# A change to a kernel

A Trainium2 kernel in Tile. Each change is traced through the code before it is run; then its result is given, and at the end why.

## The inputs

From the reference program:

~~~python
D_MODEL = 2048
BATCH = 1
SEQ = 256
DEPTH = 1
CTX_LEN = 256
GRID_W = 64
HEAD_DIM = 64
N_Q_HEADS = D_MODEL // (2 * HEAD_DIM)
N_KV_HEADS = N_Q_HEADS // 4
ATTN_WIDTH = N_Q_HEADS * HEAD_DIM
KV_WIDTH = N_KV_HEADS * HEAD_DIM
POOL_WINDOWS = (2, 4, 8, 16)
POOL_GROUPS = len(POOL_WINDOWS)
POOL_WIDTH = D_MODEL - ATTN_WIDTH
POOL_GROUP_DIM = POOL_WIDTH // POOL_GROUPS
MIX_WIDTH = ATTN_WIDTH + POOL_WIDTH
IN_WIDTH = ATTN_WIDTH + 2 * KV_WIDTH + POOL_WIDTH
D_FF = 4 * D_MODEL
WINDOW = 128
BLOCK = 128
ROPE_BASE = 10000.0
N_MOD = 6
EPS = 1e-6
NEG_INF = -1e30
HEAD_DIM_2 = 128
N_HEADS = 4
BRANCH_WIDTH = N_HEADS * HEAD_DIM_2
N_BRANCHES = 4
DIFF_DIM = HEAD_DIM_2 // 2
IDX_HEADS = 16
IDX_DIM = 64
TOPK_MAX = 256
DILATED_CONFIGS = ((128, 1), (512, 4), (2048, 16))
N_BUCKETS = 32
MAX_DISTANCE = 2048
BLOCK_Q = 128
RMS_EPS = 1e-6
N_BIAS_HEADS = 3 * N_HEADS
QKV_COLS = 3 * BRANCH_WIDTH
IN_OFFSETS = tuple(int(o) for o in np.cumsum(IN_SIZES)[:-1])
def setup_inputs(seed=0):
    out = dict(first_inputs(seed))
    for name, value in second_inputs(seed + 1).items():
        if name != "x":
            out[name + "_2"] = value
    return out
def setup_inputs(seed=0):
    import zlib
    import numpy as np
    out = dict(_drawn_inputs(seed))
    spreads = {}
    factors = {'ctx': 2.785,
     'norm_attn_w': 8.0,
     'norm_mlp_w': 4.705,
     'attn_sink': 8.0,
     'diff_lq1_2': 200.0,
     'diff_lk1_2': 6.645,
     'diff_lq2_2': 45.368,
     'diff_lk2_2': 14.811,
     'diff_subln_w_2': 4.587}
    for name, (base, spread) in spreads.items():
        noise = np.random.default_rng([zlib.crc32(name.encode()), seed]).standard_normal(out[name].shape)
        drawn = base * np.exp(spread * noise) if base else spread * noise
        out[name] = jnp.asarray(drawn.astype(out[name].dtype))
    for name, factor in factors.items():
        out[name] = (out[name] * factor).astype(out[name].dtype)
    return out
~~~

## The kernel

This version passes the check below. Parts that the changes do not touch are left out, as marked.

~~~python
from collections import deque
from contextlib import ExitStack
import concourse.bass as bass
import concourse.tile as tile
from concourse import mybir
from concourse._compat import with_exitstack
FP32 = mybir.dt.float32
F32R = mybir.dt.float32r
AF = mybir.ActivationFunctionType
OP = mybir.AluOpType
AX = mybir.AxisListType
PSUM = bass.MemoryType.PSUM
# ... lines 13 to 28 left out
def two_blocks_kernel(ctx: ExitStack, tc: tile.TileContext, I, out: bass.AP):
    nc = tc.nc
    ctx.enter_context(tc.manual_schedule())
    V, S, G, PE = nc.vector, nc.scalar, nc.gpsimd, nc.tensor
    const = ctx.enter_context(tc.tile_pool(name="const", bufs=1))
    raw_p = ctx.enter_context(tc.tile_pool(name="raw", bufs=RAW))
    w_p = ctx.enter_context(tc.tile_pool(name="w", bufs=5))
# ... lines 36 to 38 left out
    ps_p = ctx.enter_context(tc.tile_pool(name="ps", bufs=1, space=PSUM))
    banks = {"acc": 4, "ada": 1, "b": 3}
    def bank(shape, name="bk", tag="b"):
        return ps_p.tile(shape, FP32, tag=tag, name=name, bufs=banks[tag])
    def xtile(tag, dt=F32R, shape=(128, 4, 256)):
        return xr.tile(list(shape), dt, tag=tag, name="x" + tag)
    def act(out_, in_, func=AF.Copy, **kw):
        S.activation(out=out_, in_=in_, func=func, **kw)
    def sub_lo(lo, full, hi):
        V.tensor_tensor(out=lo, in0=full, in1=hi.bitcast(FP32), op=OP.subtract)
    def bc(ap, shape):
        return ap.to_broadcast(shape)
    hp, lp, cq = deque(), deque(), deque()
    ctx_on = [False]
    def step(q):
        while q:
# ... lines 55 to 61 left out
    def beside(w):
        due[0] += w
        while due[0] >= 1:
            due[0] -= 1
            step(lp)
    def tick():
        if not step(hp) and ctx_on[0]:
            step(cq)
        beside(lp_rate[0])
    def drain(q):
        while step(q):
# ... lines 73 to 75 left out
    AHEAD = 3
# ... lines 77 to 86 left out
            w_units.append((i, h))
        return i
    def add_direct(kind, key, k, src):
        i = len(items)
        items.append((kind, key, k, src))
        units.append((i, 0))
        return i
    def issue():
        i = state["issued"]
        if i >= len(items):
            return
        if items[i][1] is None:
            raws[i] = ahead_of(i)
            state["issued"] += 1
            return issue()
        if i < extra["until"] and extra["live"] < RAW_EXTRA:
            extra["live"] += 1
            from_extra.add(i)
            r = extra["pool"].tile([128, 2048], FP32, tag="raw", name="raw", bufs=RAW_EXTRA)
        elif extra["main"] < RAW:
            extra["main"] += 1
            r = raw_p.tile([128, 2048], FP32, tag="raw", name="raw")
        else:
            return
        state["issued"] += 1
        it = items[i]
        if i in with_issue:
            with_issue.pop(i)()
        if it[0] == "w":
            _, parts, kt, n = it
            v = r[:, 0:kt * n].rearrange("p (k n) -> p k n", k=kt)
            for src, c0, c1 in parts:
                nc.sync.dma_start(v[:, :, c0:c1], src.rearrange("(k p) n -> p k n", p=128))
            raws[i] = v
        elif it[0] == "ak":
            raws[i] = r[:, 0:4 * it[3].shape[1]].rearrange("p (k n) -> p k n", k=4)
            nc.sync.dma_start(raws[i], it[3].rearrange("(k p) n -> p k n", p=128))
        else:
            raws[i] = r.rearrange("p (k n) -> p k n", k=4)
            nc.sync.dma_start(r, it[3])
    def prep():
        if state["up"] >= len(units):
            return
        i, h = units[state["up"]]
        state["up"] += 1
        it = items[i]
        while i not in raws:
            issue()
        r = raws[i]
        if it[0] == "w":
            _, parts, kt, n = it
            kh = kt // 2
            wh = w_p.tile([128, kh, n], F32R, tag="wh", name="wh")
            wl = w_p.tile([128, kh, n], F32R, tag="wl", name="wl")
            src = r[h] if parts is None else r[:, h * kh:(h + 1) * kh, :]
            act(wh, src)
            sub_lo(wl, src, wh)
            wtiles[i, h] = (wh, wl)
            state["uw"] += 1
            done = h == 1
        elif it[0] == "av":
            _, key, k, _ = it
            rf = r.rearrange("p k n -> p (k n)")
            c = cst[:, k, 0:1]
            if not g_part:
                g_part.append(extra["pool"].tile([128, 2048], FP32, tag="raw", name="g_part", bufs=RAW_EXTRA))
                V.tensor_scalar(g_part[0], rf, c, None, op0=OP.mult)
            else:
                for h_ in range(2):
                    s_ = slice(1024 * h_, 1024 * h_ + 1024)
                    V.scalar_tensor_tensor(out=g_part[0][:, s_], in0=rf[:, s_], scalar=c, in1=g_part[0][:, s_],
                                           op0=OP.mult, op1=OP.add)
            done = True
        else:
            kind, key, k, _ = it
            n_k = 4 if kind == "ak" else FILL if key == ("g", 5) else 16
            n = r.shape[2]
            if k == 0:
                accs[key] = bank([128, n], "adab", "ada")
            for j in range(4):
# ... lines 167 to 173 stand in the diff
        if done:
            raws.pop(i)
            if it[1] is None:
                return
            extra["live" if i in from_extra else "main"] -= 1
            issue()
    w_used = [0]
    def next_kind():
        return items[units[state["up"]][0]][0] if state["up"] < len(units) else None
    def ahead(n=AHEAD):
        while n and state["uw"] < min(w_used[0] + AHEAD, len(w_units)) and not (
                state["hold"] is not None and state["up"] >= state["hold"] and next_kind() != "w"):
            prep()
            n -= 1
    def take(i, h, n=AHEAD):
        w_used[0] += 1
        while (i, h) not in wtiles:
            prep()
        ahead(n)
        return wtiles.pop((i, h))
    def mm3(acc, xs, wh, wl, first, last):
        hi, lo = xs
        PE.matmul(out=acc, lhsT=hi, rhs=wh, start=first, stop=False)
        PE.matmul(out=acc, lhsT=hi, rhs=wl, start=False, stop=False)
        PE.matmul(out=acc, lhsT=lo, rhs=wh, start=False, stop=last)
    def use_item(i, k0, klast, pairs, ticks=True):
        kt = items[i][2]
        kh = kt // 2
        for h in range(2):
            wh, wl = take(i, h)
            for j in range(kh):
                k = k0 + h * kh + j
                for acc, lhs in pairs:
                    mm3(acc, lhs(k), wh[:, j], wl[:, j], k == 0, k == klast)
            if ticks:
                tick()
    def new_acc(n=512):
        return bank([128, n], "acc", "acc")
    def block(idx, lhs, n=512):
        a = [new_acc(n) for _ in range(2)]
        pairs = [(a[t], (lambda k, t=t: lhs(k, t))) for t in range(2)]
        k = 0
        total = sum(items[i][2] for i in idx)
        for i in idx:
            use_item(i, k, total - 1, pairs)
            k += items[i][2]
        return a
    def pair(order, lhs, before=None):
        acc = [[new_acc() for _ in range(2)] for _ in range(2)]
        n = max(g for _, g, _ in order)
        for e, g, i in order:
            if before:
                before(g)
            use_item(i, 4 * g, 4 * n + 3, [(acc[e][t], (lambda k, t=t: lhs(k, t))) for t in range(2)])
        return acc
    def lhs_of(hi, lo):
        def f(k, t):
            s = slice(t * 128, (t + 1) * 128)
            return hi[k // 4][:, k % 4, s], lo[k // 4][:, k % 4, s]
        return f
    def w_block(w, r0, c0, kts=16, n=512):
        return [add_w("w", [(w[r0 + 512 * g:r0 + 512 * (g + 1), c0:c0 + n], 0, n)], 4, n) for g in range(kts // 4)]
    w_ada, w_in, w_out = I["w_ada"][0], I["w_in"][0], I["w_out"][0]
    w_up, w_down = I["w_mlp_up"][0], I["w_mlp_down"][0]
    w_in2, w_out2 = I["w_in_2"][0], I["w_out_2"][0]
    w_br = I["w_branch_2"][0]
    COLS = {"q0": 0, "q1": 512, "kv": 1024, "u0": 1536, "u1": 2048}
    win_blk = {}
    GROUPS = ((0, 2), (2, 2), (4, 4), (8, 4), (12, 4))
    LAST = len(GROUPS) - 1
    def ada_k(chunk, g, k):
        k0, n = GROUPS[g]
        c = chunk * D + k0 * 128
        add_direct("ak", ("col", chunk, g), k, w_ada[512 * k:512 * (k + 1), c:c + n * 128])
    ada_q, KINDS = deque(), []
    for key, chunk in (("g", 2), ("mod", 4), ("mod", 3)):
        for k in range(16):
            ada_q.append(((key, chunk), k, w_ada[128 * k:128 * (k + 1), chunk * D:(chunk + 1) * D]))
    def ada_n(n):
        for _ in range(n):
# ... lines 254 to 260 left out
    for g, (k0, n) in enumerate(GROUPS):
        nxt = [(c, g + 1, k) for c in range(2) for k in range(4)] if g < LAST else []
        for nm in IN_ORDER[g]:
            win_blk[nm, g] = add_w("w", [(w_in[128 * k0:128 * (k0 + n), COLS[nm]:COLS[nm] + 512], 0, 512)], n, 512)
            for _ in range(2):
# ... lines 266 to 282 left out
    up_blk, down_blk, fill_unit = {}, {}, []
# ... lines 284 to 291 left out
    for c in range(4):
        for n in range(4):
            up_blk[c, n] = []
            for e, g in BOTH if c + n == 0 else [] if c == 0 and n == 1 else [(0, g) for g in range(4)]:
                up_blk[c, n].append((e, g, wtile(w_up, 512 * g, c * 2048 + (n + e) * 512)))
# ... lines 297 to 308 left out
    for nm, c0, nb in (("dsa", DSA0, 3), ("sm", 0, 0), ("idx", IDXQ0, 2), ("fox", FOX0, 3), ("diff", DIFF0, 3),
# ... lines 310 to 329 left out
    b1 = b1_stack.enter_context(tc.tile_pool(name="b1", bufs=2, reuse_waits="tile"))
# ... lines 331 to 333 left out
    crows = b1.tile([32, 128], FP32, name="crows", bufs=1)
    rows_of(crows, 0, "c", 16)
    rows_of(crows, 16, "c_ctx", 16)
    extra.update(pool=b1, until=up_blk[1, 0][0][2])
    for _ in range(2):
# ... lines 339 to 349 left out
    c1 = b1.tile([128, C1_N], FP32, name="c1", bufs=1)
    vrows = b1.tile([72, 128], FP32, name="vrows", bufs=1)
    brows = b1.tile([96, 128], FP32, name="brows", bufs=1)
# ... lines 353 to 361 left out
    for _ in range(RAW + RAW_EXTRA - 2):
        issue()
    sink = b1.tile([128, 8, 2, 2], FP32, name="sink", bufs=1)
    a = I["attn_sink"]
    sink1 = b1.tile([128, 16], FP32, name="sink1", bufs=1)
    G.dma_start(sink1, bass.AP(tensor=a.tensor, offset=a.offset, ap=[[0, 128], [1, 16]]))
    gb = {}
    def gate_bias(chunk):
        gb[chunk] = b1.tile([128, 512], FP32, tag="gb", name="gb", bufs=1)
# ... lines 371 to 379 left out
    warm = b1.tile([128, 1], FP32, name="warm", bufs=1)
# ... lines 381 to 383 left out
    sg = b1.tile([128, 32], FP32, name="sg", bufs=1)
    act(sg, bk, AF.Sigmoid)
    cst = b1.tile([128, 16, 32], FP32, name="cst", bufs=1)
    G.memset(cst, 0.0)
    V.tensor_tensor(out=cst[:, :, 0:2].rearrange("p k c -> p c k"), in0=bk.rearrange("p (c k) -> p c k", c=2),
                    in1=sg.rearrange("p (c k) -> p c k", c=2), op=OP.mult)
# ... lines 390 to 397 left out
        V.tensor_copy(out=vt, in_=bk[:, 0, 0:72])
        V.tensor_copy(out=bt, in_=bk[:, 1, 0:96])
        V.tensor_tensor(out=fnw2c, in0=fnw, in1=nw2, op=OP.mult)
    gate_bias(2)
    identr = b1.tile([128, 128], F32R, name="identr", bufs=1)
    V.tensor_copy(out=identr, in_=ident)
    maskr = b1.tile([128, 2, 128], F32R, name="maskr", bufs=1)
    mask = b1.tile([128, 2, 128], FP32, tag="p", name="mask")
    G.dma_start(mask, I["mask"])
    V.tensor_copy(out=maskr, in_=mask)
    sink8 = b1.tile([128, 8, 2, 2], FP32, name="sink8", bufs=1)
    V.tensor_copy(out=sink, in_=bc(sink1.rearrange("p (a e) -> p a e", e=2)[:, :, None, :], [128, 8, 2, 2]))
    V.tensor_scalar(sink8, sink, 8.0, None, op0=OP.mult)
# ... lines 411 to 415 left out
    def squares(x2d, ss_col, pool, j=None):
        if j is None:
            j = pool.tile([128, 512], FP32, tag="rm", name="junk")
# ... lines 419 to 421 left out
    def first_norm(src, t, i):
        for q in range(4):
            squares(src[:, t, q * 512:(q + 1) * 512], ss0[:, i, q:q + 1], b1)
        V.tensor_reduce(out=sum0[:, i:i + 1], in_=ss0[:, i], axis=AX.X, op=OP.add)
# ... lines 426 to 435 left out
    shm_col = const.tile([128, 16], FP32, name="shm_col")
# ... lines 437 to 439 left out
        act(hi, src, scale=sc)
        V.scalar_tensor_tensor(out=lo, in0=src, scalar=sc, in1=hi.bitcast(FP32), op0=OP.mult, op1=OP.subtract)
    def affine(src, hi, lo, pr, k0, sc, sh):
        v = b1.tile([128, 2, 256], FP32, tag="v", name="v")
        for j in range(2):
            k = k0 + 2 * pr + j
            act(v[:, j], src[:, j], AF.Identity, scale=sc[:, k:k + 1], bias=sh[:, k:k + 1])
        act(hi[:, 2 * pr:2 * pr + 2], v)
        sub_lo(lo[:, 2 * pr:2 * pr + 2], v, hi[:, 2 * pr:2 * pr + 2])
    cq.append(ctx_norm())
    def first_cols(rows, chunk, g):
        if chunk == 0:
            colbs[g] = bank([128, 2, 4, 2], "colb")
        hp.append(first_cols_post(rows, chunk, g, colbs[g]))
        if chunk == 1:
            hp.append(h_group(g, 0))
            cq.append(h_group(g, 1))
    def first_cols_post(rows, chunk, g, colb):
        k0, n = GROUPS[g]
        for m in range(n):
            PE.matmul(out=colb[:, chunk, m, :], lhsT=rows[:, m * 128:(m + 1) * 128], rhs=c1[:, C1_SEL:C1_SEL + 2],
                      start=True, stop=True)
        s = slice(k0, k0 + n)
# ... lines 463 to 470 left out
    def mod_cols(rows, chunk):
        bk = bank([128, 4, 4], "colr")
        for m in range(4):
            PE.matmul(out=bk[:, m, :], lhsT=rows[:, m * 128:(m + 1) * 128], rhs=ident[:, 0:128:32], start=True, stop=True)
        dst = shm_col if chunk == 3 else scm_col
        V.tensor_tensor(out=dst.rearrange("p (j m) -> p m j", j=4), in0=bk,
                        in1=bt[:, 16 * chunk:16 * chunk + 16].rearrange("p (j m) -> p m j", j=4), op=OP.add)
# ... lines 478 to 482 left out
    after_item["mod"] = lambda rows, chunk: hp.append(mod_cols(rows, chunk))
    def g_done(rows, chunk):
        g_rows[chunk] = rows
        if chunk == 2:
            V.tensor_tensor(out=gb[2], in0=rows, in1=gb[2], op=OP.add)
            g_rows[2] = gb[2]
    after_item["g"] = g_done
    def h_group(g, w):
        src, dst, tag = ((xn, hx, "X"), (cn, hc, "R"))[w]
        k0, n = GROUPS[g]
        hi, lo = xtile(tag), xtile(tag)
        for pr in range(n // 2):
            bk = bank([128, 2, 256])
            for j in range(2):
                k = k0 + 2 * pr + j
                for t in range(2):
                    PE.transpose(bk[:, j, t * 128:(t + 1) * 128], src[:, t, k * 128:(k + 1) * 128], ident)
            affine(bk, hi, lo, pr, k0, sc_col[:, :, w], sh_col[:, :, w])
            dst += [(hi[:, 2 * pr + j], lo[:, 2 * pr + j]) for j in range(2)]
            yield
    proj = {}
    def emit_until(i):
        while units[state["up"]][0] < i:
            prep()
    def in_block(nm, g, more=False):
# ... lines 508 to 511 left out
        for h in range(2):
            wh, wl = take(i, h)
            for iw, w in enumerate(who):
                while len(w) < k0 + n:
                    assert step((hp, cq)[iw])
                if h == 0:
                    a += [new_acc() for _ in range(2)]
                    keys += [(("kvc" if iw else nm), t) for t in range(2)]
                for j in range(n // 2):
                    for t in range(2):
                        s = slice(t * 128, (t + 1) * 128)
                        k = h * n // 2 + j
                        hi, lo = w[k0 + k]
                        mm3(a[2 * iw + t], (hi[:, s], lo[:, s]), wh[:, j], wl[:, j], k == 0, k == n - 1)
                        if more:
                            tick()
                    tick()
        for (nm_, t), ac in zip(keys, a):
            if nm_ not in proj:
                proj[nm_] = xtile("R" if nm_ in ("kv", "kvc") else "X", FP32, (128, 2, 512))
# ... lines 532 to 537 left out
    drain(hp)
    emit_until(win_blk["q0", 0])
    for _ in range(2):
        prep()
    while len(hx) < 2:
        step(hp)
# ... lines 544 to 550 left out
    def rope(ps, nh, t, tag):
        m = b1.tile([128, 512], FP32, tag="rm", name="rm")[:, 0:nh * 64]
# ... lines 553 to 559 left out
        V.tensor_tensor(out=p3, in0=p3, in1=bc(cos[t][:, None, :], [128, nh, 64]), op=OP.mult)
        yield
        for a in range(nh // 4):
            r = b1.tile([128, 4, 2, 64], FP32, tag=tag, name="dup")
            hs = slice(4 * a, 4 * a + 4)
# ... lines 565 to 574 left out
    def k_post(j):
# ... lines 576 to 578 left out
        else:
            kr = b1.tile([128, 4, 2, 64], FP32, tag="p", name="dup")
# ... lines 581 to 583 left out
        for _ in range(LAGK):
# ... lines 585 to 588 left out
        s = slice(j * 128, (j + 1) * 128)
        for a in range(2):
            act(KH[a][:, :, s], bk[:, 2 * a:2 * a + 2])
            sub_lo(KL[a][:, :, s], bk[:, 2 * a:2 * a + 2], KH[a][:, :, s])
        yield
    def q_post(qb, t):
        s = slice(t * 128, (t + 1) * 128)
        rs = []
        for r in rope(proj[f"q{qb}"][:, t], 8, t, "pt"):
            rs.append(r)
            yield
        for _ in range(LAG):
            yield
        for a, r in enumerate(rs[-2:]):
# ... lines 603 to 607 left out
            sub_lo(q[64:128], bk[64:128], q[64:128])
# ... lines 609 to 611 left out
    def pool(a):
        un = proj[f"u{a}"]
        pm, pw = (xtile("X", FP32, (128, 2, 2, 256)) for _ in range(2))
# ... lines 615 to 617 left out
        mx_hi[2 + a], mx_lo[2 + a] = xtile("RX"[a]), xtile("RX"[a])
        pts = []
        for g in range(2):
# ... lines 621 to 625 left out
            pt = b1.tile([128, 2, 256], FP32, tag="p", name="pt")
# ... lines 627 to 642 left out
    for _ in range(2):
        KH.append(xtile("R", shape=(128, 2, 512)))
        KL.append(xtile("R", shape=(128, 2, 512)))
    for j in (2, 0, 3, 1):
        hp.append(k_post(j))
    vn = [proj[nm][:, t, 256:512] for nm in ("kv", "kvc") for t in range(2)]
    for a in range(2):
        in_block(f"u{a}", LAST, True)
        hp.append(pool(a))
    in_block("q0", LAST, True)
    QS.append(nat.tile([128, 16, 256], F32R, tag="n2", name="QS"))
    for t in range(2):
        hp.append(q_post(0, t))
    in_block("q1", LAST, True)
    while "pool" not in done:
        step(hp)
    lp.extend(hp)
    hp.clear()
    for t in range(2):
        lp.append(q_post(1, t))
    negm = b1.tile([128, 32], FP32, name="negm", bufs=1)
    psum_ = b1.tile([128, 32], FP32, name="psum_", bufs=1)
    esk = b1.tile([128, 32], FP32, name="esk", bufs=1)
    rcp = b1.tile([128, 32], FP32, name="rcp", bufs=1)
    sinkf, sink8f = (e.rearrange("p a t e -> p (a t e)") for e in (sink, sink8))
    def attn1():
        sb, pb, ob, fin = {}, {}, {}, []
        for u in range(32 + 4):
            if u < 32:
# ... lines 672 to 679 left out
                mx = b1.tile([128, 1], FP32, tag="mx", name="mx")
                V.tensor_reduce(out=mx, in_=s, axis=AX.X, op=OP.max)
                V.tensor_scalar(negm[:, u:u + 1], mx, sink8f[:, u:u + 1], -0.125, op0=OP.max, op1=OP.mult)
                p = b1.tile([128, 512], FP32, tag="p", name="p")
# ... lines 684 to 688 left out
            if 0 <= w < 32 and w % 2 == 1:
# ... lines 690 to 698 left out
                if t == 1:
                    c = slice(w - 3, w + 1)
# ... lines 701 to 704 left out
                    rw = b1.tile([128, 2, 2, 64], FP32, tag="v", name="rw")
                    V.tensor_copy(out=rw, in_=bc(rcp[:, c].rearrange("p (t e) -> p t e", t=2)[:, :, :, None], [128, 2, 2, 64]))
                    o = b1.tile([128, 2, 128], FP32, tag="v", name="o")
# ... lines 708 to 710 left out
            if 0 <= u - 1 < 32:
# ... lines 712 to 715 left out
                pt = b1.tile([128, 4, 128], FP32, tag="pt", name="pt")
# ... lines 717 to 722 left out
            if fin and fin[0][3] < u:
                pair_, rw, o, _ = fin.pop()
# ... lines 725 to 728 left out
                if pair_ % 4 == 0:
                    mx_hi[pair_ // 4], mx_lo[pair_ // 4] = xtile("X"), xtile("X")
                hi, lo = (e[pair_ // 4][:, pair_ % 4] for e in (mx_hi, mx_lo))
                o = o.rearrange("p t n -> p (t n)")
                act(hi, o)
                sub_lo(lo, o, hi)
                yield
    def g_row(chunk, n):
        bk = bank([128, 512], "grow")
        PE.matmul(out=bk, lhsT=bc(ident[:, 32 * n:32 * n + 1], [128, 128]), rhs=g_rows[chunk], start=True, stop=chunk == 2)
        if chunk == 5:
            PE.matmul(out=bk, lhsT=ones, rhs=g_part[0][:, n * 512:(n + 1) * 512], start=False, stop=True)
        g = b1.tile([128, 512], FP32, tag="rm", name="g")
        act(g, bk)
        return g
    fm = lhs_of(mx_hi, mx_lo)
    ss1 = const.tile([128, 2, 4], FP32, name="ss1")
    def add_gated(a, n, square):
        g = g_row(2, n)
        for t in range(2):
            o = b1.tile([128, 512], FP32, tag="rm", name="o")
            xs = x1[:, t, n * 512:(n + 1) * 512]
            V.tensor_tensor(out=o, in0=a[t], in1=g, op=OP.mult)
            V.tensor_tensor(out=xs, in0=xs, in1=o, op=OP.add)
            if square:
                squares(xs, ss1[:, t, n:n + 1], b1)
    lp.append(attn1())
    state["hold"] = 0
    for n in range(4):
        a = [new_acc() for _ in range(2)]
        for g in (2, 3):
            i = wo_blk[n, g]
            for h in range(2):
                wh, wl = take(i, h, 0)
                for j in range(2):
                    k = 4 * g + 2 * h + j
                    ahead(1)
                    for t in range(2):
                        mm3(a[t], fm(k, t), wh[:, j], wl[:, j], k == 8, k == 15)
                        beside(LP1)
                    if next_kind() == "an" and items[units[state["up"]][0]][0] == "an":
                        prep()
                        beside(LP1 * 1.4)
            while next_kind() == "an":
                prep()
                beside(LP1 * 1.4)
            ahead()
        add_gated(a, n, False)
        del a
    while not done["scores"]:
        step(lp)
    state["hold"] = fill_unit[0]
    xTs = []
    def x1_t(n):
        xt = xtile("R", FP32)
        xTs.append(xt)
        yield
        for pr in range(2):
            bk = bank([128, 2, 256])
            for j in range(2):
                for t in range(2):
                    c = n * 512 + (2 * pr + j) * 128
                    PE.transpose(bk[:, j, t * 128:(t + 1) * 128], x1[:, t, c:c + 128], ident)
            for j in range(2):
                k = 4 * n + 2 * pr + j
                act(xt[:, 2 * pr + j], bk[:, j], scale=scm_col[:, k:k + 1])
            yield
    for n in (0, 2):
        acc = [[new_acc() for _ in range(2)] for _ in range(2)]
        for g in (0, 1):
            if g:
                drain(lp)
            for e in range(2):
                use_item(wo_blk[n + e, g], 4 * g, 7, [(acc[e][t], (lambda k, t=t: fm(k, t))) for t in range(2)])
                if g:
                    add_gated(acc[e], n + e, True)
                    hp.append(x1_t(n + e))
    sum1 = const.tile([128, 2], FP32, name="sum1")
    V.tensor_reduce(out=sum1, in_=ss1, axis=AX.X, op=OP.add)
    rs1 = rstd_of(sum1, 2, "rs1")
    while next_kind() == "an":
        prep()
# ... lines 811 to 847 stand in the diff
            for j in range(2):
                for t in range(2):
                    PE.transpose(bk[:, j, t * 128:(t + 1) * 128], rs[t][:, (2 * pr + j) * 128:(2 * pr + j + 1) * 128], ident)
            v = b1.tile([128, 2, 256], FP32, tag="v", name="v")
            act(v, bk, AF.Square)
            V.tensor_copy(out=hi[:, 2 * pr:2 * pr + 2], in_=v)
            sub_lo(lo[:, 2 * pr:2 * pr + 2], v, hi[:, 2 * pr:2 * pr + 2])
            yield
    def x2_group(n):
        hi, lo = xtile("X"), xtile("X")
        yield
        for pr in range(2):
            bk = bank([128, 2, 256])
            for j in range(2):
                k = 4 * n + 2 * pr + j
                for t in range(2):
                    PE.transpose(bk[:, j, t * 128:(t + 1) * 128], x1[:, t, k * 128:(k + 1) * 128], ident)
            for j in range(2):
                scaled(bk[:, j], hi[:, 2 * pr + j], lo[:, 2 * pr + j], fnw2c[:, 4 * n + 2 * pr + j:4 * n + 2 * pr + j + 1])
            if pr:
                x2_hi.append(hi)
                x2_lo.append(lo)
            yield
    relb = const.tile([32, 12], FP32, name="relb")
    dist_row = dram.tile([12, 383], FP32, name="dist_row")
    dist_bias = dram.tile([12, 128, 383], FP32, name="dist_bias")
    def dist_tables():
        G.dma_start(relb, I["rel_bias_2"])
        hot, vec = (b1.tile([128, 512], FP32, tag="rm", name=nm) for nm in ("hot", "vec"))
        G.dma_start(hot[0:32, 0:384], I["bucket_hot"])
        G.dma_start(vec[0:12, 0:384], I["dist_mask"])
        for _ in range(8):
            yield
        bk = bank([128, 384], "bias")
        PE.matmul(out=bk[0:12, :], lhsT=relb, rhs=hot[0:32, 0:384], start=True, stop=True)
        vec = vec[0:12, 0:384]
        V.tensor_tensor(out=vec, in0=bk[0:12, :], in1=vec, op=OP.add)
        for _ in range(2):
            yield
        G.dma_start(dist_row, vec[:, 0:383])
        yield
    def repeat(h):
        def f():
            nc.sync.dma_start(dist_bias[h], bass.AP(tensor=dist_row.tensor, offset=dist_row.offset + h * 383, ap=[[0, 128], [1, 383]]))
# ... lines 892 to 898 stand in the diff
            V.tensor_tensor(out=gb[5], in0=g_rows[5], in1=gb[5], op=OP.add)
            g_rows[5] = gb[5]
        h_hi, h_lo = [], []
# ... lines 902 to 917 stand in the diff
            if c == 3:
                g = g_row(5, n)
            for t in range(2):
                m = macc[:, t, n * 512:(n + 1) * 512]
                if c == 0:
                    act(m, a[t])
                elif c < 3:
                    V.tensor_tensor(out=m, in0=a[t], in1=m, op=OP.add)
                else:
                    xs = x1[:, t, n * 512:(n + 1) * 512]
                    V.tensor_tensor(out=m, in0=a[t], in1=m, op=OP.add)
                    V.tensor_tensor(out=m, in0=m, in1=g, op=OP.mult)
                    V.tensor_tensor(out=xs, in0=xs, in1=m, op=OP.add)
                    squares(xs, ss2[:, t, n:n + 1], b1)
            if c == 3:
                hp.append(x2_group(n))
    x2 = x1
    r12 = const.tile([128, 2], FP32, name="r12")
    nr12 = r12
    b1_stack.close()
    b2_stack = ctx.enter_context(ExitStack())
    b2 = b2_stack.enter_context(tc.tile_pool(name="b2", bufs=2, reuse_waits="tile"))
    for h in range(2):
        narrow.append(b2.tile([128, 8, 84], FP32, tag="T", name="narrow"))
        for c0, n, at in ((IDXK0, 80, 0), (FOXF0, 4, 80)):
            G.dma_start(narrow[h][:, :, at:at + n], w_in2[1024 * h:1024 * h + 1024, c0:c0 + n].rearrange("(k p) n -> p k n", p=128))
    def wt(shape, name="w"):
        return b2.tile(list(shape), FP32, tag="w", name=name, bufs=6)
    def row_piece(r, vec, q):
        G.dma_start(r, bass.AP(tensor=vec.tensor, offset=vec.offset + q * 512, ap=[[0, 128], [1, 512]]))
        return r
    sum2 = const.tile([128, 2], FP32, name="sum2")
    V.tensor_reduce(out=sum2, in_=ss2, axis=AX.X, op=OP.add)
    rs2 = rstd_of(sum2, 2, "rs2")
    rows2 = [row_piece(wt([128, 512], "row"), I["final_norm_w"], q) for q in range(4)]
    def x2_finish():
        parts = [(t, q) for q in range(4) for t in range(2)]
        for i in range(len(parts) + 1):
            if i:
                t, q = parts[i - 1]
                squares(x2[:, t, q * 512:(q + 1) * 512], ss1[:, t, q:q + 1], b2, wt([128, 512], "junk"))
            if i < len(parts):
                t, q = parts[i]
                xs = x2[:, t, q * 512:(q + 1) * 512]
                V.scalar_tensor_tensor(out=xs, in0=xs, scalar=rs2[:, t:t + 1], in1=rows2[q], op0=OP.mult, op1=OP.mult)
            yield
        V.tensor_reduce(out=sum1, in_=ss1, axis=AX.X, op=OP.add)
        rs3 = rstd_of(sum1, 2, "rs3")
        V.tensor_tensor(out=r12, in0=rs2, in1=rs3, op=OP.mult)
        yield
    hp.append(x2_finish())
    c2 = b2.tile([128, C2_N], FP32, name="c2", bufs=1)
    G.dma_start(c2, I["c2"])
    tri, allones = c2[:, C2_TRI:C2_TRI + 128], c2[:, C2_TRI + 128:C2_TRI + 256]
    trirow = c2[:, C2_TRI:C2_TRI + 256]
    sw8 = b2.tile([128, 128], FP32, name="sw8", bufs=1)
    a = I["diff_subln_w_2"]
    G.dma_start(sw8, bass.AP(tensor=a.tensor, offset=a.offset, ap=[[0, 128], [1, 128]]))
    lqk = b2.tile([128, 4, 64], FP32, name="lqk", bufs=1)
    for i, nm in enumerate(("diff_lq1_2", "diff_lk1_2", "diff_lq2_2", "diff_lk2_2")):
        a = I[nm]
        G.dma_start(lqk[:, i], bass.AP(tensor=a.tensor, offset=a.offset, ap=[[0, 128], [1, 64]]))
    fb = b2.tile([128, 4], FP32, name="fb", bufs=1)
    a = I["fox_b_f_2"]
    G.dma_start(fb, bass.AP(tensor=a.tensor, offset=a.offset, ap=[[0, 128], [1, 4]]))
    lam = b2.tile([128, 4], FP32, name="lam", bufs=1)
    def tables():
        V.tensor_scalar(sw8, sw8, 1.0 - (0.8 - 0.6), None, op0=OP.mult)
        for i in range(2):
            pr = b2.tile([128, 64], FP32, tag="lp", name="lp", bufs=1)
            V.scalar_tensor_tensor(out=pr, in0=lqk[:, 2 * i], scalar=1.0, in1=lqk[:, 2 * i + 1], op0=OP.mult, op1=OP.mult,
                                   accum_out=lam[:, i:i + 1])
        act(lam[:, 0:2], lam[:, 0:2], AF.Exp)
        V.tensor_tensor(out=lam[:, 2:3], in0=lam[:, 0:1], in1=lam[:, 1:2], op=OP.subtract)
        V.tensor_scalar(lam[:, 3:4], lam[:, 2:3], 0.8 - 0.6, None, op0=OP.add)
        yield
    hp.append(tables())
    def bias_tile(h0):
        t = b2.tile([128, 4, 256], FP32, tag="T", name="T")
        G.dma_start(t, bass.AP(tensor=dist_bias.tensor, offset=dist_bias.offset + h0 * 128 * 383 + 127,
                               ap=[[382, 128], [128 * 383, 4], [1, 256]]))
        return t
    f2 = lhs_of(x2_hi, x2_lo)
    QT, KT, VN, done = {}, {}, {}, {}
    def ensure(*names):
        for nm in names:
            while nm not in done:
                assert step(lp), nm
    def qk_post(nats, dst):
        yield
        for pr in range(2):
            bk = bank([128, 2, 256])
            for j in range(2):
                for t in range(2):
                    c = (2 * pr + j) * 128
                    PE.transpose(bk[:, j, t * 128:(t + 1) * 128], nats[t][:, c:c + 128], ident)
            if pr:
# ... lines 1015 to 1018 left out
    def proj_t(idx, a=None, names=()):
        a = a or block(idx, f2)
# ... lines 1021 to 1027 left out
        dst = xtile("R", FP32)
        hp.append(qk_post(nats, dst))
        return dst
    ready = []
    def drain_r12():
        if not ready:
            drain(hp)
            ready.append(1)
    def proj_v(idx, *names):
        a = block(idx, f2)
        ensure(*names)
        dst = xtile("R", FP32, (128, 2, 512))
# ... lines 1040 to 1042 left out
    def have_x2(g):
        while len(x2_hi) <= g:
            assert step(hp)
# ... lines 1046 to 1052 left out
    def raw_scores(nm, u, part=None):
        t, hs, nk = UNITS[u]
        p = slice(0, 128) if part is None else slice(64 * part, 64 * part + 64)
        s = bank([128, len(hs), nk], "s")
        for i, h in enumerate(hs):
# ... lines 1058 to 1060 left out
    def biased(s, u, scale, bias):
# ... lines 1062 to 1064 left out
        b = b[:, hs[0]:hs[-1] + 1, b.shape[2] - nk:]
        V.scalar_tensor_tensor(out=L, in0=s, scalar=scale, in1=b, op0=OP.mult, op1=OP.add)
        return L
    def tops(L, nh):
        st = b2.tile([128, 3, 4], FP32, tag="st", name="st", bufs=8)
        V.tensor_reduce(out=st[:, 0, 0:nh], in_=L, axis=AX.X, op=OP.max)
# ... lines 1071 to 1089 left out
    def times_v(nm, pt, u):
# ... lines 1091 to 1093 left out
        for i, h in enumerate(hs):
# ... lines 1095 to 1101 left out
    def pipelined(stages, n=3):
        live = {}
        for i in range(n + len(stages) - 1):
            for k, f in enumerate(stages):
# ... lines 1106 to 1123 left out
    def dsa(qi, ki, w4):
        drain(hp)
        bias = bias_tile(0)
        keep = []
        for t in range(2):
            nk = 128 * (t + 1)
            sc = b2.tile([128, 256], FP32, tag="sc", name="sc")
            for pp in range(4):
                bks = [bank([128, 2, 256]) for _ in range(2)]
                for i in range(2):
                    p = 2 * pp + i
                    for e in range(2):
                        r = slice(64 * e, 64 * e + 64)
# ... lines 1137 to 1139 left out
                for e in range(2):
                    r = wt([128, 2, 256], "rel")
                    act(r[:, :, 0:nk], bks[e][:, :, 0:nk], AF.Relu, scale=0.125)
# ... lines 1143 to 1158 left out
        def first(u, _):
# ... lines 1160 to 1163 left out
        yield from pipelined((first, exps, turned("dsa"), store(0)))
        done["dsa"] = 1
    def fox(f_nat):
        drain(hp)
        f = b2.tile([128, 5, 8], FP32, name="f", bufs=1)
        x, u, s, s2, ls = (f[:, i] for i in range(5))
        V.tensor_tensor(out=x.rearrange("p (t h) -> p t h", t=2), in0=f_nat, in1=bc(fb[:, None, :], [128, 2, 4]), op=OP.add)
        V.tensor_scalar(u, x, -1.0, None, op0=OP.mult)
        V.tensor_tensor(out=u, in0=u, in1=x, op=OP.max)
        act(u, u, AF.Exp, scale=-1.0)
        V.tensor_scalar(x, x, 0.0, None, op0=OP.min)
        V.tensor_scalar(s, u, 2.0, None, op0=OP.add)
        V.reciprocal(out=s, in_=s)
        V.tensor_tensor(out=s, in0=s, in1=u, op=OP.mult)
        V.tensor_tensor(out=s2, in0=s, in1=s, op=OP.mult)
# ... lines 1179 to 1183 left out
        V.scalar_tensor_tensor(out=ls, in0=ls, scalar=-2.0, in1=s, op0=OP.mult, op1=OP.mult)
        V.tensor_tensor(out=ls, in0=ls, in1=x, op=OP.add)
        lb = [wt([128, 4, 128], "lb") for _ in range(2)]
# ... lines 1187 to 1192 left out
        PE.matmul(out=bk[:, 0], lhsT=tri, rhs=ls[:, 0:4], start=True, stop=True)
        PE.matmul(out=bk[:, 1], lhsT=allones, rhs=ls[:, 0:4], start=True, stop=False)
        PE.matmul(out=bk[:, 1], lhsT=tri, rhs=ls[:, 4:8], start=False, stop=True)
        V.tensor_copy(out=cq, in_=bk)
# ... lines 1197 to 1209 left out
        V.tensor_tensor(out=a0, in0=a0, in1=bc(c2[:, None, C2_CAUSAL + 128:C2_CAUSAL + 256], [128, 4, 128]), op=OP.add)
        V.tensor_tensor(out=a1, in0=a1, in1=bc(c2[:, None, C2_CAUSAL:C2_CAUSAL + 256], [128, 4, 256]), op=OP.add)
        yield
        def first(u, _):
            return tops(biased(raw_scores("fox", u), u, SC, (a0, a1)), len(UNITS[u][1]))
        yield from pipelined((first, exps, turned("fox"), store(1)))
        done["fox"] = 1
    def diff():
        drain(hp)
# ... lines 1219 to 1221 left out
        def first(u, _):
# ... lines 1223 to 1264 left out
        def last(u, x):
            nh = len(UNITS[u][1])
            o, st = x
            rs = rstd_of(st[:, 0, 0:nh], nh, "rsd", 128)
            ov = out_view(2, u)
            for i in range(nh):
                V.scalar_tensor_tensor(out=ov[:, i], in0=o[:, i], scalar=rs[:, i:i + 1], in1=sw8, op0=OP.mult, op1=OP.mult)
        yield from pipelined((first, second, third, fourth, fifth, sixth, seventh, eighth, last))
        done["diff"] = 1
    def dil():
        drain(hp)
        bias = bias_tile(8)
        def first(u, _):
            return tops(biased(raw_scores("dil", u), u, SC, bias), len(UNITS[u][1]))
        def third(u, x):
# ... lines 1280 to 1283 left out
            V.tensor_reduce(out=st[:, 2, 0:nh], in_=L, axis=AX.X, op=OP.add)
            return x
        yield from pipelined((first, exps, third, turned("dil"), store(3)))
# ... lines 1287 to 1292 left out
    for h in range(2):
        wh, wl = take(in2["sm"][0], h)
        for j in range(8):
            k = 8 * h + j
            hi, lo = x2_hi[k // 4][:, k % 4, :], x2_lo[k // 4][:, k % 4, :]
            PE.matmul(out=a[0:84, :], lhsT=wh[:, j], rhs=hi, start=k == 0, stop=False)
            PE.matmul(out=a[0:84, :], lhsT=wl[:, j], rhs=hi, start=False, stop=False)
            PE.matmul(out=a[0:84, :], lhsT=wh[:, j], rhs=lo, start=False, stop=k == 15)
        tick()
# ... lines 1302 to 1320 left out
    hp.append(ki_post())
    qi = [proj_t(in2["idx", j]) for j in range(2)]
# ... lines 1323 to 1335 left out
    def split_t(src_of, hi, lo, pr):
        bk = bank([128, 2, 256])
        for j in range(2):
            for t in range(2):
                PE.transpose(bk[:, j, t * 128:(t + 1) * 128], src_of(2 * pr + j, t), ident)
        act(hi[:, 2 * pr:2 * pr + 2], bk)
        sub_lo(lo[:, 2 * pr:2 * pr + 2], bk, hi[:, 2 * pr:2 * pr + 2])
    def t_post(src, hi, lo):
        yield
        for pr in range(2):
            split_t(lambda k, t: src[t][:, k * 128:(k + 1) * 128], hi, lo, pr)
            yield
    for b, nm in enumerate(("dsa", "fox", "diff", "dil")):
        a = block(in2["z", b], f2)
# ... lines 1350 to 1359 left out
        hi, lo = xtile("R"), xtile("R")
        y_hi.append(hi)
        y_lo.append(lo)
        hp.append(t_post(ys, hi, lo))
    merged = nat.tile([128, 2, D], FP32, tag="n2", name="merged")
    a = block(in2["gate", 0, 0], f2)
    for t in range(2):
        act(merged[:, t, 0:512], a[t], AF.Sigmoid, scale=r12[:, t:t + 1])
    drain(hp)
    b2_stack.close()
    b3 = ctx.enter_context(tc.tile_pool(name="b3", bufs=2, reuse_waits="tile"))
    fy = [lhs_of([y_hi[b]], [y_lo[b]]) for b in range(4)]
    m_hi, m_lo = [], []
    for n in range(4):
        for b in range(4):
            gs = [merged[:, t, 0:512] for t in range(2)] if n + b == 0 else []
            a = block(in2["gate", b, n], f2) if n + b else ()
# ... lines 1377 to 1380 left out
            a = block(br_blk[b, n], fy[b])
# ... lines 1382 to 1388 left out
        if n < 3:
            hi, lo = (b3.tile([128, 4, 256], F32R, tag="M", name="M", bufs=6) for _ in range(2))
        else:
            hi, lo = xtile("X"), xtile("X")
        m_hi.append(hi)
        m_lo.append(lo)
        hp.append(t_post([merged[:, t, n * 512:(n + 1) * 512] for t in range(2)], hi, lo))
    w_row = []
    for q in range(4):
        w_row.append(row_piece(b3.tile([128, 512], FP32, tag="row", name="row", bufs=4), I["final_norm_w_2"], q))
    fo = lhs_of(m_hi, m_lo)
    def finish(a, n, t):
        xs = x2[:, t, n * 512:(n + 1) * 512]
        V.tensor_tensor(out=xs, in0=a[t], in1=xs, op=OP.add)
# ... lines 1403 to 1405 left out
    def leave(t):
        V.tensor_reduce(out=sum2[:, t:t + 1], in_=ss2[:, t], axis=AX.X, op=OP.add)
        r = rstd_of(sum2[:, t:t + 1], 1, "rs4")
        xs = x2[:, t, 3 * 512:]
        V.tensor_tensor(out=xs, in0=xs, in1=w_row[3], op=OP.mult)
        for q in range(4):
            s = slice(q * 512, (q + 1) * 512)
# ... lines 1413 to 1417 left out
    for n in range(3):
        if n == 0:
            both = pair(wo2_blk[0], fo)
        a = both[n] if n < 2 else block(wo2_blk[1], fo)
        for t in range(2):
            finish(a, n, t)
    a = [new_acc() for _ in range(2)]
    idx = wo2_blk[2]
    for g in range(3):
        use_item(idx[g], 4 * g, 15, [(a[t], (lambda k, t=t: fo(k, t))) for t in range(2)])
    halves = [take(idx[3], h) for h in range(2)]
    for t in range(2):
        for h, (wh, wl) in enumerate(halves):
            for j in range(2):
                k = 12 + 2 * h + j
                mm3(a[t], fo(k, t), wh[:, j], wl[:, j], False, k == 15)
# ... lines 1434 to 1440 left out
def _constants():
# ... lines 1442 to 1450 left out
    for t in range(2):
        tok = i + 128 * t
        for half, pos in enumerate((tok // 64, tok % 64)):
# ... lines 1454 to 1462 left out
    for g, w in enumerate((2, 4, 8, 16)):
        lo, hi = np.clip(t - w // 2, 0, 256), np.clip(t - w // 2 + w, 0, 256)
# ... lines 1465 to 1480 left out
def kernel(**inputs):
# ... lines 1482 to 1488 left out
    for name, a in [(n, inputs[n]) for n in _INS] + list(_constants().items()):
        a = _np.ascontiguousarray(a)
        arrays[f"in_{name}_dram"] = a
        args[name] = nc.dram_tensor(f"in_{name}_dram", a.shape, _mybir.dt.from_np(a.dtype), kind="ExternalInput").ap()
    outs = []
    for i, (shape, dtype) in enumerate(_OUTS):
        dt = _mybir.dt.from_np(_np.dtype(dtype))
        outs.append(nc.dram_tensor(f"out_{i}_dram", shape, dt, kind="ExternalOutput").ap())
# ... lines 1497 to 1501 left out
~~~

## The check

Each version is built for the chip and then run in the instruction-level simulator with its race detector on. The run must end, and the outputs must be finite and agree with the reference within bounds. A version can fail by a data race, a semaphore race, a deadlock, NaN or inf, wrong values, a read of memory that it has not written, or a refusal by the build. The simulator fills memory that was never written with NaN and refuses most reads of bytes that still belong to an earlier tile. Tile gives a tile its slot at its first write; tiles of one tag take their slots in the order in which the code first writes them, while other ready work may be reordered; a deadlock over slots is found when the kernel is built.

## Change 1, to the kernel above

~~~diff
--- before.py
+++ after.py
@@ -167,7 +167,7 @@
                 PE.matmul(out=accs[key][32 * j:32 * j + 32, :], lhsT=cst[:, 4 * k + j if kind == "ak" else k, :],
                           rhs=r[:, j, :], start=k == 0, stop=k == n_k - 1)
             if k == n_k - 1:
-                rows = b1.tile([128, 512], FP32, tag="rows", name="rows", bufs=2)[:, 0:n]
+                rows = b1.tile([128, 512], FP32, tag="rows", name="rows", bufs=1)[:, 0:n]
                 act(rows, accs.pop(key))
                 after_item[key[0]](rows, *key[1:])
             done = True
@@ -811,37 +811,65 @@
     state["hold"] = None
     drain(hp)
     gate_bias(5)
-    hm_hi, hm_lo = [], []
+    hm = []
     rsb = bank([128, 256], "rsb")
     for t in range(2):
         dg = b1.tile([128, 128], FP32, tag="v", name="dg")
         V.tensor_scalar(dg, ident, rs1[:, t:t + 1], None, op0=OP.mult)
         PE.matmul(out=rsb[:, t * 128:(t + 1) * 128], lhsT=ones, rhs=dg, start=True, stop=True)
     def hm_group(n):
-        hi, lo = xtile("X"), xtile("X")
         for pr in range(2):
+            x = xtile("X", shape=(128, 2, 2, 256))
             y = xTs[n][:, 2 * pr:2 * pr + 2]
             V.tensor_tensor(out=y, in0=y, in1=bc(rsb[:, None, :], [128, 2, 256]), op=OP.mult)
             for j in range(2):
                 k = 4 * n + 2 * pr + j
-                h = hi[:, 2 * pr + j]
+                h = x[:, j, 0]
                 act(h, y[:, j], AF.Identity, bias=shm_col[:, k:k + 1])
-                V.scalar_tensor_tensor(out=lo[:, 2 * pr + j], in0=y[:, j], scalar=shm_col[:, k:k + 1],
+                V.scalar_tensor_tensor(out=x[:, j, 1], in0=y[:, j], scalar=shm_col[:, k:k + 1],
                                        in1=h.bitcast(FP32), op0=OP.add, op1=OP.subtract)
-            if pr:
-                hm_hi.append(hi)
-                hm_lo.append(lo)
+            hm.append(x)
             yield
             if n > 1:
                 yield
     def have_hm(g):
-        while len(hm_hi) <= g:
+        while len(hm) <= 2 * g + 1:
             assert step(hp)
     for n in range(4):
         hp.append(hm_group(n))
     macc = nat.tile([128, 2, D], FP32, tag="n2", name="macc")
     ss2 = const.tile([128, 2, 4], FP32, name="ss2")
     x2_hi, x2_lo = [], []
+    def turned_post(us, hi, lo):
+        for pr, u in enumerate(us):
+            v = b1.tile([128, 2, 256], FP32, tag="v", name="v")
+            V.scalar_tensor_tensor(out=v, in0=u, scalar=0.0, in1=u, op0=OP.max, op1=OP.mult)
+            act(hi[:, 2 * pr:2 * pr + 2], v)
+            yield
+            sub_lo(lo[:, 2 * pr:2 * pr + 2], v, hi[:, 2 * pr:2 * pr + 2])
+            yield
+    def turned_block(idx, hi, lo):
+        a = [new_acc() for _ in range(4)]
+        us = []
+        for q, i in enumerate(idx):
+            ws = [take(i, h) for h in range(2)]
+            for m in range(4):
+                s = slice(128 * m, 128 * m + 128)
+                for k in range(4 * q, 4 * q + 4):
+                    wh, wl = ws[k // 2 % 2]
+                    x = hm[k // 2][:, k % 2]
+                    first = [(a[m], wh, x.rearrange("p e t -> p (e t)")), (a[m][:, 0:256], wl, x[:, 0])]
+                    for n, (to, w, x_) in enumerate(reversed(first) if k == 15 else first):
+                        PE.matmul(out=to, lhsT=w[:, k % 2, s], rhs=x_, start=k + n == 0, stop=k == 15 and n == 1)
+                if q == 3:
+                    if m % 2 == 0:
+                        us.append(b1.tile([128, 2, 256], FP32, tag="p", name="u"))
+                    t = b1.tile([128, 256], FP32, tag="t", name="t")
+                    act(t, a[m][:, 256:512])
+                    V.tensor_tensor(out=us[-1][:, m % 2], in0=a[m][:, 0:256], in1=t, op=OP.add)
+                if m % 2:
+                    tick()
+        hp.append(turned_post(us, hi, lo))
     def up_post(rs, hi, lo):
         for pr in range(2):
             bk = bank([128, 2, 256])
@@ -892,7 +920,9 @@
         return f
     for h in range(12):
         with_issue[down_blk[1, 0][0] + h] = repeat(h)
-    fh = lhs_of(hm_hi, hm_lo)
+    def fh(k, t):
+        s = slice(t * 128, (t + 1) * 128)
+        return hm[k // 2][:, k % 2, 0, s], hm[k // 2][:, k % 2, 1, s]
     for c in range(4):
         if c == 1:
             lp.append(dist_tables())
@@ -902,16 +932,18 @@
         for n in range(4):
             if c + n == 0:
                 both = pair(up_blk[c, n], fh, have_hm)
-            a = both[n] if c == 0 and n < 2 else block([i for _, _, i in up_blk[c, n]], fh)
-            rs = []
-            for t in range(2):
-                r = b1.tile([128, 512], FP32, tag="p", name="r")
-                act(r, a[t], AF.Relu)
-                rs.append(r)
             hi, lo = xtile("R"), xtile("R")
             h_hi.append(hi)
             h_lo.append(lo)
-            hp.append(up_post(rs, hi, lo))
+            if c == 0 and n < 2:
+                rs = []
+                for t in range(2):
+                    r = b1.tile([128, 512], FP32, tag="p", name="r")
+                    act(r, both[n][t], AF.Relu)
+                    rs.append(r)
+                hp.append(up_post(rs, hi, lo))
+            else:
+                turned_block([i for _, _, i in up_blk[c, n]], hi, lo)
         fd = lhs_of(h_hi, h_lo)
         for n in range(4):
             a = block(down_blk[c, n], fd)
~~~

### Trace

**Step 1. The hunks, in order.**
- Hunk 1: tag `rows` in pool b1 goes from 2 buffers to 1 (2 KiB per partition each).
- Hunk 2: `hm_hi`/`hm_lo` become one list `hm`, of tag X tiles shaped [128,2,2,256] (two k, then hi/lo, then 256 tokens). `have_hm` counts them.
- Hunk 2, new code: `turned_post` uses tags `v` and `p`. `turned_block` uses four `acc` banks, two `p` tiles, a new tag `t` (1 KiB, 2 buffers) and both halves of a weight item at once.
- Hunk 3: `fh` indexes `hm`.
- Hunk 4: `c == 0, n < 2` keeps the old path with `up_post`. All other (c, n) call `turned_block`. The hi/lo R tiles are created before the activations.

**Step 2. Space.** `rows` gives back 2 KiB and `t` takes 2 x 1 KiB. An X tile is still 1024 fp32 elements, and there are still two per group. The sum is unchanged.

**Step 3. `hm` indexing.** Group n, pair pr is appended as entry 2n+pr, and k = 4n+2pr+j, so `hm[k // 2][:, k % 2]` is right for k = 0, 7 and 15. `len(hm) <= 2 * g + 1` keeps stepping until 2g+2 entries exist. Each append comes after the ACT write of `x[:, j, 0]` and the V write of `x[:, j, 1]`. The old path's `fh` returns [128,128] slices of hi and lo, as before.

**Step 4. Arithmetic of `turned_block`.** `lhsT=w[:, k % 2, s]` is [128,128], and `ws[k // 2 % 2]` picks half 0 for k = 4q, 4q+1 and half 1 for 4q+2, 4q+3. The rhs `x.rearrange("p e t -> p (e t)")` is 512 columns, one whole bank.
- k = 0: the 512-wide matmul starts the group, and `wl` times hi then adds to columns 0:256.
- k = 7: both accumulate.
- k = 15: the order is reversed, so the 512-wide matmul carries `stop`.

Columns 256:512 hold lo times wh, and `t` carries them to the add. V has one PSUM input, which is legal. ACT and V both read `a[m]`, but V needs `t`, so those reads are ordered. `max(u,0)*u` is relu squared. The values are right.

**Step 5. Weight buffers.** Two takes before any matmul hold two tiles, and `ahead` prepares three more, so five of five are in use. The fifth reuses a tile whose readers were already emitted. This closes on `bufs=5` and `AHEAD = 3`.

**Step 6. Does `rows` with one buffer block?** For group 0, whether an hp step lies between the completion of chunk 0 and that of chunk 1 is open (the items are in left-out lines). Without one, the second `act(rows, ...)` would wait for the PE reads in `first_cols_post(…, 0, …)`, emitted at the following `step(hp)`. The printed PE work before those reads needs nothing from ACT behind that write, so the engines can still progress. Where mod 4, mod 3 and g 5 complete stands in left-out lines, so this place stays open without a finding.

**Step 7. The first `turned_block`: c = 0, n = 2. What is pending when it begins?** `pair` has filled all four acc banks, `both[0][0..1]` and `both[1][0..1]`; `banks = {"acc": 4,...}`.
- n = 0: `act(r, both[0][t], AF.Relu)` writes two tiles of tag `p`. No `bufs` is given, so b1's `bufs=2` holds and both slots are taken. `up_post(rs, ...)` is only appended to hp.
- n = 1: no tick or step lies between. `act(r, both[1][0], AF.Relu)` needs a `p` slot. The slot of rs[0] of n = 0 is free only after its last reader, the transpose of `rs[t][:, (2 * pr + j) * 128:...]` with pr = 1. That is the second step of `up_post(0)`, not yet emitted. ACT stands at this instruction until PE reaches those transposes.

**Step 8. Could the passing version wait like this as well?** Yes. Its n = 2 called `block`, which takes only two acc banks, those of `both[0]`, freed by the n = 0 activations. It ticked after each half, so after two halves, whose weights were prepared beforehand, both `up_post(0)` steps were on PE. Nothing on PE before them needed ACT's blocked instruction.

**Step 9. The same walk in the new code.** `a = [new_acc() for _ in range(4)]`, q = 0:
- Both takes call `prep` only, and `prep` never steps hp.
- m = 0 and m = 1 write `a[0]` and `a[1]` into the two banks of `both[0]`. Their weights were prepared ahead.
- After m = 1 comes `tick()`. At best it emits `up_post(0)` pr = 0: four transposes per the loops over j and t, which read the first halves of rs[0] and rs[1]. Leftover steps of `hm_group(3)` in hp could only delay this.
- m = 2 first writes `a[2]`. All four acc banks are held: two by `a[0]` and `a[1]`, which are unfinished until q = 3, and two by `both[1]`. The bank of `both[1][0]` is released only by `act(r, both[1][0], AF.Relu)`.
- That act waits for the pr = 1 transposes, which enter the PE stream at the tick after m = 3, behind the `a[2]` matmul.

The cycle is: PE's `a[2]` matmul waits for the ACT Relu of `both[1]`, the Relu waits for a `p` slot, the slot waits for PE's pr = 1 transposes, and these stand behind the `a[2]` matmul. The Trainium skill's TensorE page keeps matmuls in program order and pulls only weight loads ahead, so the chip does not undo it. The kernel runs under `tc.manual_schedule()`, so the written order is taken as each engine's order.

**Step 10. Does an unseen line break the cycle?** The body of `step` is left out. It is used as one advance per call (`assert step(hp)` inside `while` loops, and `drain` repeats it). `up_post`'s body between its transposes and its end is printed and yields once per pr. Line 902's region precedes the n loop, so it cannot step an `up_post` appended within the loop.

**Step 11. Later blocks.** From n = 3 on, two p tiles per block meet six ticks before q = 3, and `turned_post` needs only V and ACT. The trouble lies at the hand-over from the old path to the new one.

**Step 12. Weighing.** Indices, flags, space and weight slots hold. The slot cycle at c = 0, n = 2 between `p` and `acc` follows from printed lines and does not depend on timing. The build should find it as a deadlock over slots. The remaining doubt is whether the builder may move the pr = 1 transposes ahead of the `a[2]` matmul. The single `rows` buffer is a second, less certain risk of the same kind.

Verdict before the run: it deadlocks (chance of passing: 12 in 100).

### Result

The version deadlocked.

~~~text
DeadlockException: Deadlock detected!
Tile raw_4085 (needed by I-4086, InstDMACopy from kernel.py::119) is waiting for a slot of tag 'raw' (without tag= or offset=, a tile's tag is its name) of pool 'raw' (bufs=3); all of that tag's slots are held by raw_3885, raw_3925, raw_3965.
Tile r_4071 (needed by I-4072, InstActivation from kernel.py::46) is waiting for a slot of tag 'p' of pool 'b1' (bufs=2); all of that tag's slots are held by r_4065, r_4067.
Tile acc_4079 (needed by I-4116, InstMatmult from kernel.py::863) is waiting for a slot of tag 'acc' (without tag= or offset=, a tile's tag is its name) of pool 'ps' (bufs=4); all of that tag's slots are held by acc_3737, acc_3738, acc_4077, acc_4078.
If the tiles on a line above must be live at the same time, raise bufs= for their tag or give some of them another tag.
  line 1529, in kernel: with _tile.TileContext(nc) as tc:
~~~

## Trying a fix

Step 9 found it: r_4065 and r_4067 are the `p` tiles of n = 0, r_4071 is the Relu of `both[1][0]`, acc_4079 is `a[2]`, and acc_3737 and acc_3738 are `both[1]`. `up_post(0)` can be emitted before the n = 1 Relus.

~~~diff
--- before.py
+++ after.py
@@ -937,4 +937,5 @@
             h_lo.append(lo)
             if c == 0 and n < 2:
+                drain(hp)
                 rs = []
                 for t in range(2):
~~~

At n = 1 the drain puts both transpose groups of `up_post(0)` on PE before the Relus and `a[2]`, so the `p` slots free, the Relus run and the `both[1]` banks free. At n = 0 it at most finishes `hm_group`. No space is added. The remaining risk is a later fault in unexecuted parts: one `rows` buffer, or the left-out `with_issue` timing. Success is likely. Chance of passing: 77 in 100.

The patched version passed the check.

The run confirms that emitting `up_post(0)` before the n = 1 Relus removes the cycle; the patched version was not run on a chip. The patch cures the fault and leaves the change in place: `up_post(0)` is emitted before the `n = 1` Relus instead of inside the first `turned_block`. That the n = 0 drain at most finishes `hm_group` is likely, since `step` is left out, and no run tested it alone. A `drain(hp)` at the start of `turned_block` is another place, untried.

## Why change 1 failed

The deciding rule is that a slot stays held until its last reader, and each engine keeps the written order. The first half is Tile's slot rule; the second is inferred from `tc.manual_schedule()`, and the reported deadlock agrees with it.

Before the change, `block` protected the same Relus: it took two accumulators, the banks that the n = 0 Relus had freed, and ticked after each weight half.

On a chip. The build stops while the instructions are being ordered, so no program exists and nothing reaches a chip.

The trace in hindsight. The verdict was right. Steps 7 and 9 decided it, and the message shows both of their slot counts. Step 6 rested on left-out item lines. Its doubt is settled for this check: the patched version keeps `bufs=1` for `rows` and passes. Step 10 inferred the left-out body of `step` from its uses, and the result agrees. It misplaces line 902, which opens the `n` loop instead of preceding it. The last hunk of change 1 prints that part of the loop, and no line there steps `hp` between the `n = 0` append of `up_post` and the call of `turned_block` at `n = 2`, so the step's conclusion stands. Step 12's doubt is settled too: the pr = 1 transposes were not moved ahead of the `a[2]` matmul. The trace did not foresee the `raw` wait, which is likely downstream: its slots are freed by weight splits, and their ACT half queues behind the blocked Relu.

To carry over. When a block under a manual schedule starts taking more buffers of a tag at once, list who still holds them, and check that the instruction freeing them does not wait, directly or through another slot, for an instruction that stands in its engine's order behind the one that waits for the buffer.
